# A change to a kernel

A Trainium2 kernel in Tile. Each change is traced through the code before it is run; then its result is given, and at the end why.

## The inputs

From the reference program:

~~~python
D_MODEL = 1024
BATCH = 1
SEQ = 256
DEPTH = 1
HEAD_DIM = 64
DIL_GROUPS = ((128, 1), (512, 4), (2048, 16))
A_HEADS_PER_GROUP = 4
A_HEADS = A_HEADS_PER_GROUP * len(DIL_GROUPS)
A_OUT = A_HEADS_PER_GROUP * HEAD_DIM
B_HEADS = 4
B_V_DIM = 2 * HEAD_DIM
B_OUT = B_HEADS * B_V_DIM
C_HEADS = 4
C_OUT = C_HEADS * HEAD_DIM
IDX_HEADS = 8
IDX_DIM = 64
TOPK_MAX = 256
D_FF = 2816
NUM_BUCKETS = 32
MAX_DISTANCE = 2048
BIAS_HEADS = A_HEADS + B_HEADS + C_HEADS
Q_BLOCK = 128
RMS_EPS = 1e-6
A_QKV_COLS = 3 * A_HEADS * HEAD_DIM
B_QK_COLS = 4 * B_HEADS * HEAD_DIM
B_V_COLS = B_HEADS * B_V_DIM
C_COLS = C_HEADS * HEAD_DIM + 2 * HEAD_DIM
IDX_COLS = IDX_HEADS * IDX_DIM + IDX_DIM + IDX_HEADS
GATE_COLS = 3 * D_MODEL
N_IN = A_QKV_COLS + B_QK_COLS + B_V_COLS + C_COLS + IDX_COLS + GATE_COLS
DEPTH_2 = 2
MEM_LEN = 256
MLA_HEADS = 8
MLA_NOPE = 64
MLA_ROPE = 32
MLA_V = 64
MLA_Q_RANK = 384
MLA_KV_RANK = 256
ROPE_BASE = 10000.0
NSA_HEADS = 8
NSA_KV_HEADS = 2
NSA_DH = 64
def setup_inputs(seed=0):
    out = dict(first_inputs(seed))
    for name, value in second_inputs(seed + 1).items():
        if name != "x":
            out[name + "_2"] = value
    return out
def setup_inputs(seed=0):
    import zlib
    import numpy as np
    out = dict(_drawn_inputs(seed))
    spreads = {}
    factors = {'diff_lambda': 6.145,
     'ffn2_norm': 3.001,
     'ln_in_g_2': 2.715,
     'ln_mem_g_2': 8.0,
     'ln_mem_b_2': 5.563,
     'mla_cq_g_2': 8.0,
     'mla_ckv_g_2': 8.0,
     'nsa_pe_k_2': 8.0,
     'nsa_w1_k_2': 3.304,
     'nsa_b1_k_2': 8.0,
     'nsa_w2_k_2': 3.446,
     'nsa_pe_v_2': 8.0,
     'nsa_b1_v_2': 8.0,
     'ffn_conv_b_2': 6.474}
    for name, (base, spread) in spreads.items():
        noise = np.random.default_rng([zlib.crc32(name.encode()), seed]).standard_normal(out[name].shape)
        drawn = base * np.exp(spread * noise) if base else spread * noise
        out[name] = __import__('jax').numpy.asarray(drawn.astype(out[name].dtype))
    for name, factor in factors.items():
        out[name] = (out[name] * factor).astype(out[name].dtype)
    return out
~~~

## The kernel

This version passes the check below. Parts that the changes do not touch are left out, as marked.

~~~python
import math
from contextlib import ExitStack
import numpy as np
import concourse.bacc as bacc
import concourse.bass as bass
import concourse.tile as tile
from concourse import bass_utils, mybir
F32 = mybir.dt.float32
F32R = mybir.dt.float32r
BF16 = mybir.dt.bfloat16
AF = mybir.ActivationFunctionType
ALU = mybir.AluOpType
AX = mybir.AxisListType.X
S = 256
D = 1024
DFF = 2816
NEG = -float(2.0 ** 100)
SENT = -3.0e38
ALPHA = 4.0 ** 0.25
DIL = ((128, 1), (512, 4), (2048, 16))
P = 128
NRAW, NSPLIT, NPT, CV = 2, 4, 4, 512
def cols(*rs):
    return np.concatenate([np.arange(a, b) for a, b in rs])
def weight_plan():
# ... lines 26 to 48 left out
    for l in range(2):
        L = str(l)
# ... lines 51 to 60 left out
        plan["up" + L] = ("ffn_w_up_2", l, [cols((j * P, j * P + P), (DFF + j * P, DFF + j * P + P)) for j in range(2, 22)], 8)
        plan["dn" + L] = ("ffn_w_down_2", l, [r(D)], 2)
    return plan
def pack_weight(inp, entry):
    src, layer, groups, kc = entry
    if isinstance(src, tuple):
        if src[0] == "|":
            w = np.concatenate([inp[s][layer] for s in src[1:]], axis=0)
        else:
            w = np.concatenate([inp[s][layer] for s in src], axis=1)
    else:
        w = inp[src][layer]
    nk = w.shape[0] // P
    flat, info = [], []
    off = 0
    for g in groups:
        wg = w[:, g].reshape(nk, P, len(g))
        for k in range(0, nk, kc):
            p = np.ascontiguousarray(wg[k:k + kc].transpose(1, 0, 2))
            n = p.shape[1] * p.shape[2]
            info.append((off, n, p.shape[2]))
            off += p.size
            flat.append(p.reshape(-1))
    return np.concatenate(flat), info
VEC = ["ffn1_norm", "mix_norm", "ffn2_norm", "ln_in_g_2", "ln_in_b_2", "ln_mem_g_2", "ln_mem_b_2"]
VEC_L = ["ln1_g_2", "ln1_b_2", "ln2_g_2", "ln2_b_2", "ln3_g_2", "ln3_b_2"]
def rel_bucket(dist):
    n = np.maximum(dist, 0)
    nf = np.maximum(n, 1).astype(np.float32)
    large = 16 + (np.log(nf / np.float32(16)) / np.float32(math.log(128)) * np.float32(16)).astype(np.int32)
    return np.where(n < 16, n, np.minimum(large, 31))
def shape_constants():
# ... lines 93 to 99 left out
    for g, (w, d) in enumerate(DIL + ((S, 1),)):
        ok = (dist >= 0) & (dist <= w) & (dist % d == 0)
        onehot[rel_bucket(dist)[ok], g, u[ok]] = 1.0
        neg[4 * g:4 * g + 4 if g < 3 else 20, ~ok] = NEG
    c["onehot"] = onehot
    c["uneg"] = neg
# ... lines 106 to 129 left out
    c["maskb"] = cm.astype(ml_dtypes.bfloat16)
    c["identb"] = np.eye(P).astype(ml_dtypes.bfloat16)
    return c
def pack(inp):
# ... lines 134 to 139 left out
    for l in range(2):
        rows += [inp[v][l] for v in VEC_L]
    arrays["vec"] = np.stack(rows)
    arrays["rel_bias"] = inp["rel_bias"]
    arrays["dlam"] = inp["diff_lambda"].reshape(1, 256)
# ... lines 145 to 165 left out
    arrays.update({"c_" + k: v for k, v in shape_constants().items()})
    return {k: np.ascontiguousarray(v) for k, v in arrays.items()}, where
class Kern:
    def __init__(self, tc, ctx, a, where):
        self.tc, self.nc, self.a, self.where = tc, tc.nc, a, where
        nc = self.nc
        pool = lambda n, b=1, **k: ctx.enter_context(tc.tile_pool(name=n, bufs=b, **k))
        self.cst = pool("cst")
        self.wp = pool("wp")
        self.act = pool("act")
        self.tmp = pool("tmp", 2)
        self.sm = pool("sm", 8)
        self.ps = pool("ps", 2, space=bass.MemoryType.PSUM)
        self.X = [self.act.tile([P, D], F32, name=f"X{t}") for t in range(2)]
        self.xT = [self.act.tile([P, 8, S], F32R, name="xT" + x) for x in "hl"]
        for t in range(2):
            nc.sync.dma_start(self.X[t], a["x"][t])
        self.ident = self.const("ident", [P, P], F32)
        self.identb = self.const("identb", [P, P], BF16)
        self.mhalf = self.cst.tile([P, 16], F32, name="mhalf")
        nc.vector.memset(self.mhalf, -0.5)
        self.deferred = []
        self.jobs = []
    def const(self, name, shape, dt, pool=None):
        t = (pool or self.cst).tile(shape, dt, name="c_" + name)
        self.nc.sync.dma_start(t, self.a["c_" + name])
        return t
    def acc(self, shape=(P, 512)):
        return self.ps.tile(list(shape), F32, name="acc", tag="acc", bufs=4)
    def mm(self, shape=(P, 512)):
        return self.ps.tile(list(shape), F32, name="mm", tag="mm", bufs=2)
    def tp(self, shape=(P, 512)):
        return self.ps.tile(list(shape), F32, name="tp", tag="tp", bufs=2)
    def small(self, n, name="sm"):
        return self.sm.tile([P, n], F32, name=name, tag=f"sm{n}")
    def later(self, f):
        if f is not None:
            self.deferred.append(f)
    def flush(self):
        fs, self.deferred = self.deferred, []
        for f in fs:
            f()
    def fill(self, n=1):
        for _ in range(n):
            if self.jobs:
                self.jobs.pop(0)()
    def weave(self, gens, fills=(), skew=0):
# ... lines 213 to 215 left out
        def stage(g):
            nonlocal done, used
            ok = next(g, None) is not None
            done += 1
            while used < len(fills) and used * total < done * len(fills):
                fills[used]()
                used += 1
            return ok
        for i in range(len(gens) + skew):
            if i < len(gens):
                stage(gens[i])
            if i >= skew:
                while stage(gens[i - skew]):
                    pass
        while used < len(fills):
            fills[used]()
            used += 1
    def piece(self, name, i, pool=None):
        nc = self.nc
        off, n, width = self.where[name][i]
        src = self.a["w_" + name]
        raw = self.wp.tile([P, 2048], F32, name="wraw", tag="wraw", bufs=NRAW)
        hi, lo = [(pool or self.wp).tile([P, 2048], F32R, name="w" + x, tag="w" + x, bufs=2 if pool else NSPLIT)
                  for x in ("hi", "lo")]
        nc.sync.dma_start(raw[:, :n], bass.AP(tensor=src.tensor, offset=src.offset + off, ap=[[n, P], [1, n]]))
        for j in range(0, n, CV):
            e = min(n, j + CV)
            self.split(hi[:, j:e], lo[:, j:e], raw[:, j:e])
        v = lambda z: z[:, :n].rearrange("p (c n) -> p c n", n=width)
        return v(hi), v(lo)
    def product(self, out, pairs, first=True, last=True):
        n = len(pairs)
        for i, (x, y) in enumerate(((0, 0), (0, 1), (1, 0))):
            for j, (L, R) in enumerate(pairs):
                self.nc.tensor.matmul(out, L[x], R[y], start=first and i == j == 0, stop=last and i == 2 and j == n - 1)
    def split(self, hi, lo, src):
        self.nc.scalar.activation(hi, src, AF.Copy)
        self.nc.vector.tensor_tensor(lo, src, hi, op=ALU.subtract)
    def gain(self, i):
        g = self.act.tile([P, D], F32, name="gain", tag="gain", bufs=2)
        v = self.a["vec"]
        self.nc.sync.dma_start(g, bass.AP(tensor=v.tensor, offset=v.offset + i * D, ap=[[0, P], [1, D]]))
        return g
    def power(self, src, scale, eps):
        n = src.shape[-1]
        v = self.small(n, "pv")
        self.nc.vector.tensor_scalar(v, src, scale, eps, op0=ALU.mult, op1=ALU.add)
        r = self.small(n, "pr")
        self.nc.gpsimd.tensor_tensor(r, v, self.mhalf[:, :n], op=ALU.pow)
        return r
    def rms_x(self, t, g):
        nc = self.nc
        xn = self.tmp.tile([P, D], F32, name="xn", tag="xn")
        ss = self.small(1, "ss")
        nc.scalar.activation(xn, self.X[t], AF.Square, accum_out=ss)
        r = self.power(ss, 1.0 / D, 1e-6)
        for j in range(2):
            sl = slice(j * 512, j * 512 + 512)
            nc.vector.scalar_tensor_tensor(xn[:, sl], self.X[t][:, sl], r, g[:, sl], op0=ALU.mult, op1=ALU.mult)
        return xn
    def layer_norm(self, x, g, b):
        nc = self.nc
        st = self.sm.tile([P, 2, 6], F32, name="st", tag="st")
        for j in range(2):
            nc.vector.bn_stats(st[:, j], x[:, j * 512:j * 512 + 512])
        mv = self.small(2, "mv")
        nc.vector.bn_aggr(mv, st)
        r = self.power(mv[:, 1:2], 1.0, 1e-5)
        for j in range(2):
            sl = slice(j * 512, j * 512 + 512)
            nc.vector.scalar_tensor_tensor(x[:, sl], x[:, sl], mv[:, 0:1], g[:, sl], op0=ALU.subtract, op1=ALU.mult)
            nc.vector.scalar_tensor_tensor(x[:, sl], x[:, sl], r, b[:, sl], op0=ALU.mult, op1=ALU.add)
        return x
    def transpose(self, src, n):
        p = self.tp((P, n, P))
        for c in range(n):
            self.nc.tensor.transpose(p[:, c], src[:, c * P:(c + 1) * P], self.ident)
        return p
    def to_xT(self, t, src, dst=None):
        hi, lo = self.half(dst or self.xT, t)
        for j in range(2):
            p = self.transpose(src[:, j * 512:j * 512 + 512], 4)
            self.split(hi[:, j * 4:j * 4 + 4], lo[:, j * 4:j * 4 + 4], p)
    def half(self, xT, t):
        return [z[:, :, t * P:t * P + P] for z in xT]
    def hand_over(self, srcs, fills=1, both=False):
        self.to_xT(0, srcs[0])
        self.fill(fills)
        if both:
            self.to_xT(1, srcs[1])
        else:
            self.later(lambda: self.to_xT(1, srcs[1]))
    def units(self, name, xT, evac, groups=None, kp=2, outer="g"):
        info = self.where[name]
        ws = {}
        def unit(g, t):
            for gg in ([g] if outer == "g" else range(len(info) // kp)):
                if gg not in ws:
                    ws[gg] = [self.piece(name, gg * kp + k) for k in range(kp)]
            w = ws[g]
            width = info[g * kp][2]
# ... lines 317 to 322 left out
            self.later(evac(g, t, ps[:, :width]))
        gs = range(len(info) // kp) if groups is None else groups
        order = [(g, t) for g in gs for t in range(2)] if outer == "g" else [(g, t) for t in range(2) for g in gs]
        return [lambda g=g, t=t: unit(g, t) for g, t in order]
    def unitsT(self, name, xT, evac, groups=None):
        def unit(g):
            w = self.piece(name, g)
            ps = self.mm((P, 2, S))
            for f in range(2):
                self.product(ps[:, f], [([z[:, k, f * P:f * P + P] for z in w], [z[:, k] for z in xT]) for k in range(8)])
            self.flush()
            self.later(evac(g, ps))
        return [lambda g=g: unit(g) for g in (range(len(self.where[name])) if groups is None else groups)]
    def run(self, us):
        for u in us:
            u()
    def down_units(self, name, hT, accs, wk):
        pieces = {}
        def run(t, i):
            if i not in pieces:
                pieces[i] = self.piece(name, i, wk)
            w = pieces[i]
            for n in range(2):
                self.product(accs[t][n], [(hT(t, i, c), [z[:, c, n * 512:n * 512 + 512] for z in w]) for c in range(2)],
                             i == 0, i == 10)
        return run
    def swiglu(self, f, wk, norm, extra={}):
        nc = self.nc
        accs = [[self.acc() for n in range(2)] for t in range(2)]
        H, W = {}, {}
        def up(t, i):
            if i not in W:
                W[i] = [self.piece(f + "_gu", i * 2 + k) for k in range(2)]
            w = W[i]
            ps = self.mm()
            for k in range(2):
                self.product(ps, [([z[:, 4 * k + c, t * P:t * P + P] for z in self.xT], [z[:, c] for z in w[k]])
                                  for c in range(4)], k == 0, k == 1)
            self.flush()
            th = wk.tile([P, 256], F32, name="th", tag="th")
            nc.scalar.activation(th, ps[:, :256], AF.Tanh, scale=0.5)
            h1 = wk.tile([P, 256], F32, name="h1", tag="h1")
            nc.vector.scalar_tensor_tensor(h1, th, 1.0, ps[:, :256], op0=ALU.add, op1=ALU.mult)
            h2 = wk.tile([P, 256], F32, name="h2", tag="h2")
            nc.vector.tensor_tensor(h2, h1, ps[:, 256:], op=ALU.mult)
            def turn():
                p = self.transpose(h2, 2)
                hh, hl = H[t, i] = [wk.tile([P, 2, P], F32R, name="h" + x, tag=f"h{x}{t}", bufs=3) for x in "hl"]
                self.split(hh, hl, p)
            self.later(turn)
        dn = self.down_units(f + "_dn", lambda t, i, c: [z[:, c] for z in H[t, i]], accs, wk)
        def resid(t):
            for n in range(2):
                sl = slice(n * 512, n * 512 + 512)
                nc.vector.scalar_tensor_tensor(self.X[t][:, sl], accs[t][n], 0.25, self.X[t][:, sl],
                                               op0=ALU.mult, op1=ALU.add)
            return norm(t)
        for i in range(11):
            up(0, i)
            up(1, i)
            if i in extra:
                extra[i]()
            if i:
                dn(0, i - 1)
                if i < 10:
                    dn(1, i - 1)
        self.flush()
        dn(0, 10)
        r0 = resid(0)
        dn(1, 9)
        dn(1, 10)
        return r0, resid(1)
    def softmax_rows(self, ps, n, p, sums):
        nc = self.nc
        nm = self.small(4, "nm")
        nc.vector.tensor_reduce(nm[:, :n], ps, axis=AX, op=ALU.max, negate=True)
        for h in range(n):
            nc.scalar.activation(p[:, h], ps[:, h], AF.Exp, bias=nm[:, h:h + 1], accum_out=sums[:, h:h + 1])
    def p_transposed(self, p, n, wk, on_act=False):
        nc = self.nc
        pt = wk.tile([P, 4, P], F32, name="pt", tag="pt", bufs=NPT)
        t = self.transpose(p, n)
        if on_act:
            nc.scalar.activation(pt[:, :n], t, AF.Copy)
        else:
            nc.vector.tensor_copy(pt[:, :n], t)
        return pt
    def qk_norm(self, ps, nh, wk):
        nc = self.nc
        q = wk.tile([P, 512], F32, name="qn", tag="w2k", bufs=4)
        w = q[:, :nh * 64].rearrange("p (h e) -> p h e", e=64)
        nc.scalar.activation(q[:, :nh * 64], ps, AF.Square)
        ss = self.small(8, "ss8")
        nc.vector.tensor_reduce(ss[:, :nh], w, axis=AX, op=ALU.add)
        r = self.power(ss[:, :nh], 1.0 / 64, 1e-6)
        nc.vector.tensor_tensor(w, ps.rearrange("p (h e) -> p h e", e=64), r[:, :, None].to_broadcast([P, nh, 64]),
                                op=ALU.mult)
        return q
    def bias_tables(self, wk):
        nc = self.nc
        rb = wk.tile([32, 20], F32, name="rb")
        nc.sync.dma_start(rb, self.a["rel_bias"])
        big = wk.tile([P, 8, 384], F32, name="big", tag="late")
        oh = big[:32, :4]
        nc.sync.dma_start(oh, self.a["c_onehot"])
        self.udram = self.tc.dram_tile([20, 384], F32, name="udram")
        for i, (lo, hi) in enumerate(((0, 4), (4, 8), (8, 12), (12, 20))):
            p = self.tp()
            nc.tensor.matmul(p[:hi - lo, :384], rb[:, lo:hi], oh[:, i], start=True, stop=True)
            u, n = big[:8, 4 + i % 2], big[:8, 6 + i % 2]
            nc.sync.dma_start(n[:hi - lo], self.a["c_uneg"][lo:hi])
            nc.vector.tensor_tensor(u[:hi - lo], p[:hi - lo, :384], n[:hi - lo], op=ALU.add)
            nc.sync.dma_start(self.udram[lo:hi], u[:hi - lo])
    def bias_load(self, wk, sets):
        nc = self.nc
        u = self.udram
        hi = wk.tile([P, 6, S], F32R, name="bhi", tag="bhi")
        lo = wk.tile([P, 6, S], F32R, name="blo", tag="blo")
        at = 0
        for first, step, n in sets:
            raw = self.tmp.tile([P, 4, S], F32, name="hraw", tag="xn")
            nc.sync.dma_start(raw[:, :n], bass.AP(tensor=u.tensor, offset=u.offset + first * 384,
                                                  ap=[[1, P], [step * 384, n], [1, S]]))
            self.split(hi[:, at:at + n], lo[:, at:at + n], raw[:, :n])
            at += n
        return hi, lo
    def bias_mm(self, ps, b):
        nc = self.nc
        nc.tensor.matmul(ps, self.flip, b[0], start=True, stop=False)
        nc.tensor.matmul(ps, self.flip, b[1], start=False, stop=False)
    def mixer_setup(self, wk):
        nc, a = self.nc, self.a
        flip = self.const("flip", [P, P], F32, wk)
        self.flip = wk.tile([P, P], F32R, name="flipr")
        nc.vector.tensor_copy(self.flip, flip)
        self.causal = self.const("causal", [P, S], F32, wk)
        qkg = self.qkg = wk.tile([P, 7], F32, name="qkg")
        nc.sync.dma_start(qkg, a["qkg"])
        nc.vector.tensor_scalar(qkg[:, 0:6:2], qkg[:, 0:6:2], 0.125, None, op0=ALU.mult)
        nc.vector.tensor_scalar(qkg[:, 6:7], qkg[:, 6:7], 0.8, None, op0=ALU.mult)
        dl = wk.tile([P, 512], F32, name="dl", tag="w2k", bufs=4)
        d = a["dlam"]
        nc.sync.dma_start(dl[:, :S], bass.AP(tensor=d.tensor, offset=d.offset, ap=[[0, P], [1, S]]))
        dp = dl[:, 256:384].rearrange("p (i e) -> p i e", i=2)
        dv = dl[:, :256].rearrange("p (i j e) -> p i j e", i=2, j=2)
        nc.vector.tensor_tensor(dp, dv[:, :, 0], dv[:, :, 1], op=ALU.mult)
        de = wk.tile([P, 2], F32, name="de")
        nc.vector.tensor_reduce(de, dp, axis=AX, op=ALU.add)
        nc.scalar.activation(de, de, AF.Exp)
        nlam = self.nlam = wk.tile([P, 1], F32, name="nlam")
# ... lines 473 to 475 left out
    def mixer(self, wk, norm):
        nc, a = self.nc, self.a
        xT, qkg = self.xT, None
        cb = wk.tile([P, 8, S], F32, name="cb", tag="cb")
        widx = wk.tile([P, 2, 8], F32, name="widx")
        va = wk.tile([P, 2, 768], F32, name="va")
        vb = wk.tile([P, 2, 512], F32, name="vb")
        vc = wk.tile([P, 2, 64], F32, name="vc")
        oa = wk.tile([P, 2, 256], F32, name="oa")
        oc = wk.tile([P, 2, 256], F32, name="oc")
        th = wk.tile([P, 2, 2 * D], F32, name="th")
        selb = [wk.tile([P, S], BF16, name=f"selb{t}") for t in range(2)]
        def scaled(dst, src, c):
            nc.scalar.activation(dst, src, AF.Identity, scale=self.qkg[:, c:c + 1])
        def ev_idx(g_, t, ps):
            q = wk.tile([P, 512], F32, name="qi", tag="w2k", bufs=4)
            nc.scalar.activation(q, ps, AF.Copy)
            def turn():
                p = self.transpose(q, 4)
                nc.vector.tensor_copy(cb[:, 0:4, t * P:t * P + P], p)
            return turn
        def ev_c(g_, t, ps):
            q = self.qk_norm(ps[:, :320], 5, wk)
            dup = wk.tile([P, 4, 64], F32, name="dup", tag="dup")
# ... lines 500 to 503 left out
            def turn():
                p = self.tp((P, 4, P))
                for c in range(2):
                    nc.tensor.transpose(p[:, c], q[:, c * P:c * P + P], self.ident)
                    nc.tensor.transpose(p[:, 2 + c], dup[:, 2 * c:2 * c + 2], self.ident)
                sl = slice(t * P, t * P + P)
                scaled(cb[:, 5:7, sl], p[:, 0:2], 4)
                scaled(cb[:, 7, sl], p[:, 2], 5)
                nc.vector.tensor_copy(cb[:, 4, sl], p[:, 3])
            return turn
        def ev_aqk(g_, t, ps):
            q = self.qk_norm(ps, 8, wk)
            def turn():
                p = self.transpose(q, 4)
                sl = slice(t * P, t * P + P)
                nq = min(max(6 - 4 * g_, 0), 4)
                if nq:
                    scaled(qka[:, g_ * 4:g_ * 4 + nq, sl], p[:, :nq], 0)
                if nq < 4:
                    nc.vector.tensor_scalar(qka[:, g_ * 4 + nq:g_ * 4 + 4, sl], p[:, nq:], self.qkg[:, 1:2], None,
                                            op0=ALU.mult)
            return turn
        def ev_v(g_, t, ps):
            dst = (va[:, t, :512], va[:, t, 512:], vb[:, t])[g_]
            nc.scalar.activation(dst, ps, AF.Copy)
        def nk(t):
            return (256, 0) if t else (128, 128)
        def index(t):
            n, c0 = nk(t)
            nh = 512 // n
            w = wk.tile([P, S], F32, name="sc", tag="sc", bufs=2)[:, :n]
            for k0 in range(0, 4, nh):
                pss = [self.acc((P, nh, n)) for i in range(2)]
                for c in range(nh):
                    for i in range(2):
                        h = slice(i * 64, i * 64 + 64)
                        nc.tensor.matmul(pss[i][:, c], cb[h, k0 + c, t * P:t * P + P], cb[h, 4, :n],
                                         start=True, stop=True)
                for i in range(2):
                    r = wk.tile([P, 512], F32, name="rl", tag="w2k", bufs=4).rearrange("p (c k) -> p c k", k=n)
                    nc.scalar.activation(r, pss[i], AF.Relu, scale=0.125 * 8 ** -0.5)
                    for c in range(nh):
                        k = 2 * (k0 + c) + i
                        nc.vector.scalar_tensor_tensor(w, r[:, c], widx[:, t, k:k + 1],
                                                       self.causal[:, c0:] if k == 0 else w, op0=ALU.mult, op1=ALU.add)
                yield 1
            for i in range(8):
# ... lines 551 to 554 left out
        def attend_c(t, bias):
            n, c0 = nk(t)
            pss = [self.acc((P, 2, n)) for i in range(2)]
            for i in range(2):
                self.bias_mm(pss[i], [b[:, i::2, c0:] for b in bias])
                for h in range(2):
                    nc.tensor.matmul(pss[i][:, h], self.identb, selb[t][:, :n], start=False, stop=False)
            for h in range(2):
                for i in range(2):
                    sl = slice(i * 64, i * 64 + 64)
                    nc.tensor.matmul(pss[i][:, h], cb[sl, 5 + h, t * P:t * P + P], cb[sl, 7, :n], start=False, stop=h == 1)
            pr, ris = [], []
            for i in range(2):
                p = wk.tile([P, 512], F32, name="pc", tag="w2k", bufs=4)
# ... lines 569 to 584 left out
        def attend_a(s0, t, bias):
            n, c0 = nk(t)
            banks = [(0, 2), (2, 3)] if t else [(0, 3)]
            pss = [[], []]
            for g0, g1 in banks:
                for i in range(2):
                    pss[i].append(self.acc((P, g1 - g0, n)))
                    self.bias_mm(pss[i][-1], [b[:, i, g0:g1, c0:] for b in bias])
                for gg in range(g0, g1):
                    for i in range(2):
                        sl = slice(i * 64, i * 64 + 64)
                        c = 2 * gg + s0 // 2
                        nc.tensor.matmul(pss[i][-1][:, gg - g0], qka[sl, c, t * P:t * P + P], qka[sl, 6 + c, :n],
                                         start=False, stop=gg == g1 - 1)
            prs, ris = [], []
            for i in range(2):
                pr = self.tmp.tile([P, D], F32, name="pa", tag="xn")
# ... lines 602 to 604 left out
                for b, f in enumerate(flat):
                    nc.vector.tensor_reduce(mx[:, b:b + 1], f, axis=AX, op=ALU.max, negate=True)
                if t:
                    nc.vector.tensor_tensor(mx[:, 0:1], mx[:, 0:1], mx[:, 1:2], op=ALU.min)
# ... lines 609 to 633 left out
        qka = wk.tile([P, 12, S], F32, name="qka", tag="late")
        idx[1]()
        self.run(self.units("in_c", xT, ev_c))
        fills = self.units("in_aqk", xT, ev_aqk) + self.units("in_v", xT, ev_v)
        self.run(fills[:2])
        self.weave([index(0), index(1)], fills[2:5])
        bias = [b[:, :4] for b in self.bias_load(wk, [(16, 1, 4)])]
        self.weave([attend_c(0, bias), attend_c(1, bias)], fills[5:])
        bt = wk.tile([P, 8, S], F32, name="bt", tag="cb")
        def ev_bqk(g_, t, ps):
            q = self.qk_norm(ps, 8, wk)
            def turn():
                p = self.transpose(q, 4)
                scaled(bt[:, g_ * 4:g_ * 4 + 4, t * P:t * P + P], p, 2 + g_)
            return turn
        late = {}
        def ev_gate(g_, t, ps):
            i, n = divmod(g_, 2)
            dst = late["y"][:, t, n * 512:n * 512 + 512] if i == 2 else th[:, t, i * D + n * 512:i * D + n * 512 + 512]
            nc.scalar.activation(dst, ps, AF.Tanh, scale=0.5)
        fills = self.units("in_bqk", xT, ev_bqk) + self.units("in_gate", xT, ev_gate)
# ... lines 655 to 659 left out
        l = wk.tile([P, 3 * D], F32, name="late", tag="late")
        ob = l[:, :D].rearrange("p (t c) -> p t c", t=2)
        y = late["y"] = l[:, D:].rearrange("p (t c) -> p t c", t=2)
        def attend_b(h0, t, bias):
# ... lines 664 to 675 left out
            for i in range(2):
                p = wk.tile([P, 512], F32, name="pb", tag="w2k", bufs=4)
# ... lines 678 to 696 left out
        def turn_ac(t):
            hi, lo = self.half(xT, t)
            p = self.tp((P, 4, P))
            for c in range(2):
                nc.tensor.transpose(p[:, c], oa[:, t, c * P:c * P + P], self.ident)
                nc.tensor.transpose(p[:, 2 + c], oc[:, t, c * P:c * P + P], self.ident)
            self.split(hi[:, 0:4], lo[:, 0:4], p)
# ... lines 704 to 717 left out
        def turn_b(t):
            hi, lo = self.half(xT, t)
            sq = wk.tile([P, 512], F32, name="sq", tag="w2k", bufs=4)
# ... lines 721 to 726 left out
            def turn():
                p = self.transpose(ob[:, t], 4)
                g = self.qkg[:, 6:7]
                nc.scalar.activation(hi[:, 4:8], p, AF.Identity, scale=g)
                nc.vector.scalar_tensor_tensor(lo[:, 4:8], p, g, hi[:, 4:8], op0=ALU.mult, op1=ALU.subtract)
# ... lines 732 to 735 left out
        def branch_b(n, t):
            if n not in wb:
                wb[n] = self.piece("br_b", n)
            yy = y[:, t, n * 512:n * 512 + 512]
            ps = self.mm()
            self.product(ps, [([z[:, 4 + c, t * P:t * P + P] for z in xT], [z[:, c] for z in wb[n]]) for c in range(4)])
            self.flush()
            b = th[:, t, D + n * 512:D + n * 512 + 512]
            nc.vector.scalar_tensor_tensor(b, b, 1.0, ps, op0=ALU.add, op1=ALU.mult)
            nc.vector.tensor_tensor(yy, yy, b, op=ALU.add)
# ... lines 746 to 756 left out
        def ev(n, t, ps):
            xs = self.X[t][:, n * 512:n * 512 + 512]
            nc.vector.scalar_tensor_tensor(xs, ps, 0.5, xs, op0=ALU.mult, op1=ALU.add)
            if n == 1:
                res.append(norm(t))
# ... lines 762 to 769 left out
    def out_norm(self, name, add, norm):
        res = []
        def ev(n, t, ps):
            add(t, n, ps, self.X[t][:, n * 512:n * 512 + 512])
            if n == 1:
                res.append(norm(t))
        self.run(self.units(name, self.xT, ev))
        return res
    def layer_params(self, l, wk):
        nc = self.nc
        lp = wk.tile([P, 263], F32, name="lp")
        nc.sync.dma_start(lp, self.a["lpar"][l][:, :263])
        self.cqg, self.ckvg, self.b1 = lp[:, 0:3], lp[:, 3:5], lp[:, 5:7]
        self.pe = lp[:, 7:71].rearrange("p (s h i) -> p s h i", s=2, h=2)
        self.w2k, self.w2v = lp[:, 71:199], lp[:, 199:263]
    def memory_units(self, l, memT, wk):
        nc = self.nc
        kv = self.kv[l] = self.tc.dram_tile([P, 8, 512], F32, name=f"kv{l}")
        def keep(i, ps):
            s = wk.tile([P, 512], F32, name="kvs", tag="kvs", bufs=2)
            nc.scalar.activation(s, ps, AF.Copy)
            nc.sync.dma_start(kv[:, i], s)
        us = self.unitsT(f"xk{l}", memT, lambda g, ps: keep(g, ps.rearrange("p f s -> p (f s)")))
        return us + self.units(f"xv{l}", memT, lambda g, t, ps: keep(4 + 2 * t + g, ps))
    def nsa_mla(self, l, wk, fills):
# ... lines 795 to 799 left out
        nqT = wk.tile([P, 4, S], F32, name="nqT")
        skT = [wk.tile([P, S], F32, name=f"skT{i}") for i in range(2)]
        sv = [wk.tile([P, 2, P], F32, name=f"sv{i}") for i in range(2)]
        cT = wk.tile([P, 2, 5, S], F32R, name="cT", tag="ct")
        cT = [cT[:, x] for x in range(2)]
        kr = wk.tile([P, 2, 32], F32, name="kr")
        gate = wk.tile([P, 2, 24], F32, name="gate")
        kc2 = wk.tile([P, 2, 2, 15, 16], F32, name="kc2", tag="kc")
        om = [self.tmp.tile([P, D], F32, name="om", tag="xn") for t in range(2)]
        def rotate(dst, src, t, nh):
            C = rope[:, t, None, 0:32].to_broadcast([P, nh, 32])
            m = wk.tile([P, 4, 32], F32, name="rot", tag="rot", bufs=2)[:, :nh]
            w = wk.tile([P, 4, 32], F32, name="rot2", tag="rot2", bufs=2)[:, :nh]
            nc.vector.tensor_tensor(w, src, C, op=ALU.mult)
            for i in range(2):
                sn = rope[:, t, None, 32 + i * 16:48 + i * 16].to_broadcast([P, nh, 16])
                nc.vector.tensor_tensor(m[:, :, i * 16:i * 16 + 16], src[:, :, 16 - i * 16:32 - i * 16], sn, op=ALU.mult)
            nc.vector.tensor_tensor(dst, w, m, op=ALU.add)
        def latent(t, ps, n, g, c0):
            q = wk.tile([P, 512], F32, name="lat", tag="w2k", bufs=4)
# ... lines 820 to 823 left out
            def turn():
                p = self.transpose(q, n)
                for c in range(n):
                    hi, lo = [z[:, c0 + c, t * P:t * P + P] for z in cT]
                    nc.scalar.activation(hi, p[:, c], AF.Identity, scale=g[:, c:c + 1])
                    nc.vector.scalar_tensor_tensor(lo, p[:, c], g[:, c:c + 1], hi, op0=ALU.mult, op1=ALU.subtract)
            return turn
        def ev_tok(g, t, ps):
            if g == 0:
                nc.scalar.activation(sv[0][:, t], ps[:, 384:512], AF.Copy)
                return latent(t, ps[:, :384], 3, self.cqg, 0)
            turn = latent(t, ps[:, :256], 2, self.ckvg, 3)
            nc.scalar.activation(sv[1][:, t], ps[:, 288:416], AF.Copy)
            nc.scalar.activation(gate[:, t], ps[:, 416:440], AF.Tanh, scale=0.5)
            rotate(kr[:, t:t + 1], ps[:, None, 256:288], t, 1)
            nc.vector.tensor_scalar(gate[:, t], gate[:, t], 0.5, 0.5, op0=ALU.mult, op1=ALU.add)
            return turn
# ... lines 841 to 855 left out
        def ev_uq(g, t, ps):
            if t == 0:
                qT[g] = wk.tile([96, 4, S], F32, name="qT", tag="qT")
            q = wk.tile([P, 4, 96], F32, name="q96", tag="q96", bufs=3)
# ... lines 860 to 862 left out
            def turn():
                p = self.tp((96, 4, P))
                for h in range(4):
                    nc.tensor.transpose(p[:, h], q[:, h], self.ident)
                nc.scalar.activation(qT[g][:, :, t * P:t * P + P], p, AF.Copy, scale=96 ** -0.5)
            return turn
        wkv = []
        def ukv(g, t):
            if not wkv:
                wkv.append(self.piece(f"ukv{l}", 0))
            w = wkv[0]
            if t == 0:
                kT[g] = wk.tile([96, 4, S], F32, name="kT", tag="kT")
                vm[g] = wk.tile([P, 2, 4, 64], F32, name="vm", tag="vm")
# ... lines 877 to 880 left out
            k = wk.tile([P, 4, 96], F32, name="k96", tag="q96", bufs=3)
# ... lines 882 to 885 left out
            def turn():
                p = self.tp((96, 4, P))
                for h in range(4):
                    nc.tensor.transpose(p[:, h], k[:, h], self.ident)
                nc.vector.tensor_copy(kT[g][:, :, t * P:t * P + P], p)
            self.later(turn)
        def pv(o, pt, nh, n, v):
            for h in range(nh):
                for k in range(n // P):
                    nc.tensor.matmul(o[:, h], pt[:, h * (n // P) + k], v(k, h), start=k == 0, stop=k == n // P - 1)
        def attend_mla(g, t, h0):
            n = 256 if t else 128
            nh = 512 // n
            ps = self.acc((P, nh, n))
            for h in range(nh):
                nc.tensor.matmul(ps[:, h], qT[g][:, h0 + h, t * P:t * P + P], kT[g][:, h0 + h, :n], start=True, stop=False)
                nc.tensor.matmul(ps[:, h, n - P:], self.identb, self.maskb[:, P:], start=False, stop=True)
            p = wk.tile([P, 512], F32, name="pm", tag="w2k", bufs=4)
            sums = self.small(4, "sums")
# ... lines 905 to 915 left out
        def weigh(t, o, f, r0, nh, first):
            dst = om[t][:, 512:].rearrange("p (g r e) -> p g r e", g=2, e=64)[:, :, r0:r0 + nh]
            fb = f[:, :, :, None].to_broadcast([P, 2, nh, 64])
            if first:
                nc.vector.tensor_tensor(dst, o, fb, op=ALU.mult)
            else:
                m = wk.tile([P, 512], F32, name="wo", tag="w2k", bufs=4)
                m = m[:, :nh * P].rearrange("p (g r e) -> p g r e", g=2, e=64)
                nc.vector.tensor_tensor(m, o, fb, op=ALU.mult)
                nc.gpsimd.tensor_tensor(dst, dst, m, op=ALU.add)
        def gates(t, b, r0, nh):
            return gate[:, t].rearrange("p (g r b) -> p b g r", g=2, b=3)[:, b, :, r0:r0 + nh]
        def attend_nsa(t, r0, b):
            n, c0 = (256, 0) if t else (128, 128)
            nh = 512 // n
            pss = [self.acc((P, nh, n)) for i in range(2)]
            for i in range(2):
                h0 = i * 4 + r0
                nc.tensor.matmul(pss[i], self.identb, self.alibi[:, h0:h0 + nh, c0:], start=True, stop=False)
            for h in range(nh):
                for i in range(2):
                    sl = slice(i * 64, i * 64 + 64)
                    nc.tensor.matmul(pss[i][:, h], nqT[sl, r0 + h, t * P:t * P + P], skT[b][sl, :n],
                                     start=False, stop=h == nh - 1)
            sums = self.small(8, "nsum")
            f = self.small(8, "fn")
            prs = []
            for i in range(2):
                p = wk.tile([P, 512], F32, name="pm", tag="w2k", bufs=4)
# ... lines 945 to 957 left out
        def compress():
            hid = wk.tile([P, 2, 2, 16], F32, name="hid")
            tmp = wk.tile([P, 2, 2, 16], F32, name="hidt")
            raw = wk.tile([32, 2, P], F32, name="hraw")
            nc.vector.memset(hid, 0.0)
            for s in range(2):
                w1 = self.wp.tile([P, 2048], F32, name="w1", tag="wraw", bufs=NRAW)
                nc.sync.dma_start(w1, a["w1"][2 * l + s])
                ps = self.tp((P, P))
                for i in range(16):
                    nc.tensor.matmul(ps[:30], kc2[:, s, :, :, i], w1[:, i * P:i * P + P], start=i == 0, stop=i == 15)
                nc.vector.tensor_copy(raw[:30, s], ps[:30])
            for s in range(2):
                ps = self.tp((P, 2, 15))
                nc.tensor.transpose(ps, raw[:30, s], self.ident[:30, :30])
                nc.scalar.activation(hid[:, s, :, 0:15], ps, AF.Identity, bias=self.b1[:, s:s + 1])
            c = math.sqrt(2.0 / math.pi)
# ... lines 975 to 981 left out
            ps = self.tp((P, 32))
            nc.tensor.matmul(ps, self.w2k, hid[:, 0], start=True, stop=True)
            kcmp = wk.tile([P, 2, 16], F32, name="kcmp")
            nc.vector.tensor_copy(kcmp, ps)
            rep = wk.tile([P, 2, 4, 16], F32, name="rep")
            nc.vector.tensor_copy(rep, hid[:, 1, :, None, :].to_broadcast([P, 2, 4, 16]))
            yield 1
            ps = self.tp((P, 64))
            nc.tensor.matmul(ps, rep, self.w2v, start=True, stop=True)
            vbd = wk.tile([P, 8, 64], F32, name="vbd", tag="kc")
            nc.vector.tensor_tensor(vbd, ps[:, None, :].to_broadcast([P, 8, 64]),
                                    self.misc[:, 2:10, None].to_broadcast([P, 8, 64]), op=ALU.mult)
            cmp["k"], cmp["v"] = kcmp, vbd
        def attend_cmp(t):
            kcmp, vbd = cmp["k"], cmp["v"]
            pss = [self.acc((P, 4, 16)) for i in range(2)]
            for i in range(2):
                nc.tensor.matmul(pss[i], self.identb, self.alicmp[:, t, 4 * i:4 * i + 4], start=True, stop=False)
            for r in range(4):
                for i in range(2):
                    sl = slice(i * 64, i * 64 + 64)
                    nc.tensor.matmul(pss[i][:, r], nqT[sl, r, t * P:t * P + P], kcmp[sl, i], start=False, stop=r == 3)
            nm = self.small(8, "nmc")
            p = wk.tile([P, 8, 16], F32, name="pcm", tag="pcm", bufs=2)
# ... lines 1006 to 1018 left out
            o = self.tp()
            nc.tensor.matmul(o, pt[:, 0], vbd, start=True, stop=True)
            weigh(t, o.rearrange("p (g r e) -> p g r e", g=2, e=64), f3, 0, 4, False)
        self.run(self.units(f"tok{l}", xT, ev_tok))
        fea = self.unitsT(f"fea{l}", xT, ev_fea)
        uq = self.units(f"uq{l}", cT, ev_uq, kp=1)
        self.run(fea)
        self.run(uq[:2])
        ukv(0, 0)
        ukv(0, 1)
# ... lines 1029 to 1031 left out
        self.weave([attend_nsa(1, 0, 0), attend_mla(0, 0, 0), compress(), attend_nsa(1, 2, 0), attend_mla(0, 1, 0),
                    attend_nsa(0, 0, 0), attend_mla(0, 1, 2)], fills[:half], skew=1)
        self.run(uq[2:])
        ukv(1, 0)
        ukv(1, 1)
# ... lines 1037 to 1040 left out
    def memory_attend(self, l, wk, fills):
        nc, xT = self.nc, self.xT
        kv = wk.tile([P, 8, 512], F32, name="kv")
        nc.sync.dma_start(kv, self.kv[l])
        kT = kv[:, :4].rearrange("p g (f s) -> p (g f) s", f=2)
        v = kv[:, 4:].rearrange("p (t g) n -> p t (g n)", t=2)
        qT = wk.tile([P, 8, S], F32, name="xqT")
        us = self.unitsT(f"xq{l}", xT, lambda g, ps: nc.scalar.activation(qT[:, 2 * g:2 * g + 2], ps, AF.Copy,
                                                                          scale=0.0625) and None)
        def attend(h0, t):
            ps = self.acc((P, 2, S))
            for h in range(2):
                for c in range(2):
                    k = 2 * (h0 + h) + c
                    nc.tensor.matmul(ps[:, h], qT[:, k, t * P:t * P + P], kT[:, k], start=c == 0, stop=c == 1)
            p = wk.tile([P, 2, S], F32, name="px", tag="w2k", bufs=4)
# ... lines 1057 to 1072 left out
            self.split(hi[:, h0 * 2:h0 * 2 + 4], lo[:, h0 * 2:h0 * 2 + 4], o)
        self.run(us[:3])
        self.weave([attend(0, 0), attend(0, 1), attend(2, 0), attend(2, 1)], us[3:] + list(fills), skew=1)
    def conv_ffn(self, l, cw, wk, norm):
        nc, xT = self.nc, self.xT
        accs = [[self.acc() for n in range(2)] for t in range(2)]
        H = {}
        def ev(j, ps):
            us = [wk.tile([P, S], F32, name=n, tag=n) for n in ("ug", "ua")]
# ... lines 1082 to 1090 left out
            th = wk.tile([P, S], F32, name="th", tag="th")
# ... lines 1092 to 1094 left out
            hh, hl = H[j] = [wk.tile([P, S], F32R, name="h" + x, tag="h" + x, bufs=6) for x in "hl"]
            nc.scalar.activation(hh, ua, AF.Copy)
            nc.gpsimd.tensor_tensor(hl, ua, hh, op=ALU.subtract)
        dn = self.down_units(f"dn{l}", lambda t, i, c: [z[:, t * P:t * P + P] for z in H[2 * i + c]], accs, wk)
        def resid(t):
            for n in range(2):
                xs = self.X[t][:, n * 512:n * 512 + 512]
                nc.vector.scalar_tensor_tensor(xs, xs, ALPHA, accs[t][n], op0=ALU.mult, op1=ALU.add)
            return norm(t)
        turned = [self.tp((P, 2, S)) for j in range(2)]
        def ev_x(g_, t, ps):
            u = wk.tile([P, 512], F32, name="ux", tag="ux")
            nc.scalar.activation(u, ps, AF.Copy)
            def turn():
                for j in range(2):
                    for f in range(2):
                        c = (2 * f + j) * P
                        nc.tensor.transpose(turned[j][:, f, t * P:t * P + P], u[:, c:c + P], self.ident)
                    if t == 1:
                        ev(j, turned[j])
            return turn
        up = self.unitsT(f"up{l}", xT, lambda g, ps: ev(g + 2, ps))
        self.run(self.units(f"ux{l}", xT, ev_x))
        for i in range(1, 11):
            up[2 * i - 2]()
            up[2 * i - 1]()
            if i > 1:
                dn(0, i - 2)
                dn(1, i - 2)
        dn(0, 9)
        dn(0, 10)
        r0 = resid(0)
        dn(1, 9)
        dn(1, 10)
        return r0, resid(1)
def deep(nc):
    return lambda t, n, ps, xs: nc.vector.scalar_tensor_tensor(xs, xs, ALPHA, ps, op0=ALU.mult, op1=ALU.add)
def program(tc, a, where, out, upto=99):
    nc = tc.nc
    with ExitStack() as ctx:
        K = Kern(tc, ctx, a, where)
        def rms(i):
            g = K.gain(i)
            return lambda t: K.rms_x(t, g)
        def ln(i):
            g, b = K.gain(i), K.gain(i + 1)
            return lambda t: K.layer_norm(K.X[t], g, b)
        def stop(n):
            if upto == n:
                K.flush()
                for t in range(2):
                    nc.sync.dma_start(out[t], K.X[t])
            return upto <= n
        g = K.gain(0)
        K.hand_over([K.rms_x(t, g) for t in range(2)])
        with tc.tile_pool(name="f1", bufs=2) as wk:
            K.hand_over(K.swiglu("ffn1", wk, rms(1)))
        if stop(1):
            return
        with tc.tile_pool(name="mx", bufs=1) as wk:
            K.hand_over(K.mixer(wk, rms(2)))
        if stop(2):
            return
        b2 = ctx.enter_context(tc.tile_pool(name="b2", bufs=1))
        K.rope = K.const("rope", [P, 2, 64], F32, b2)
        K.misc = K.const("misc", [P, 10], F32, b2)
        K.alibi = K.const("alibi", [P, 8, S], BF16, b2)
        K.alicmp = K.const("alicmp", [P, 2, 8, 16], BF16, b2)
        K.maskb = K.const("maskb", [P, S], BF16, b2)
        K.kv = {}
        memT = [b2.tile([P, 8, S], F32R, name="mT" + x) for x in "hl"]
        with tc.tile_pool(name="f2", bufs=2) as wk:
            g, b = K.gain(5), K.gain(6)
            extra = {}
            for t in range(2):
                m = K.tmp.tile([P, D], F32, name="mem", tag="xn")
                nc.sync.dma_start(m, a["mem"][t])
                extra[2 * t + 1] = lambda m=m: K.layer_norm(m, g, b)
                extra[2 * t + 2] = lambda t=t, m=m: K.to_xT(t, m, memT)
            mem = [K.memory_units(l, memT, b2) for l in range(2)]
            K.jobs = mem[0]
            if upto == 3:
                K.swiglu("ffn2", wk, lambda t: None, extra)
                stop(3)
                return
            K.hand_over(K.swiglu("ffn2", wk, ln(3), extra))
        if stop(4):
            return
        for l in range(2):
            with tc.tile_pool(name=f"nm{l}", bufs=1) as w:
                keep = 0 if l == 0 else 1
                fills = K.jobs[:len(K.jobs) - keep]
                K.jobs = K.jobs[len(fills):] or mem[1]
                om = K.nsa_mla(l, w, fills)
                K.to_xT(0, om[0])
                K.later(lambda: K.to_xT(1, om[1]))
                K.hand_over(K.out_norm(f"out{l}", deep(nc), ln(7 + 6 * l)), both=True)
            if stop(5 + 3 * l):
                return
            with tc.tile_pool(name=f"xa{l}", bufs=1) as w:
                K.memory_attend(l, w, [])
                K.hand_over(K.out_norm(f"xo{l}", deep(nc), ln(9 + 6 * l)))
            if stop(6 + 3 * l):
                return
            with tc.tile_pool(name=f"ff{l}", bufs=2) as w:
                cw = w.tile([P, 4, 44], F32, name="cw", bufs=1)
                nc.sync.dma_start(cw, a["lpar"][l][:, 263:439])
                nc.vector.tensor_scalar(cw[:, :, :22], cw[:, :, :22], 0.5, None, op0=ALU.mult)
                if l == 0:
                    K.hand_over(K.conv_ffn(l, cw, w, ln(11)))
                else:
                    norm = ln(17)
                    def last(t):
                        norm(t)
                        nc.sync.dma_start(out[t], K.X[t])
                    K.conv_ffn(l, cw, w, last)
            if l == 0 and stop(7):
                return
def build(arrays, where, upto=99):
    nc = bacc.Bacc("TRN2", target_bir_lowering=False, num_devices=1)
    a = {k: nc.dram_tensor(k, v.shape, mybir.dt.from_np(v.dtype), kind="ExternalInput").ap() for k, v in arrays.items()}
    out = nc.dram_tensor("out", (2, P, D), F32, kind="ExternalOutput").ap()
    with tile.TileContext(nc) as tc:
        program(tc, a, where, out, upto)
    return nc
def kernel(**inputs):
    inp = {k: np.asarray(v) for k, v in inputs.items()}
    arrays, where = pack(inp)
    nc = build(arrays, where)
    res = bass_utils.run_bass_kernel_spmd(nc, [arrays], core_ids=[0])
    return res.results[0]["out"].reshape(1, S, D)
~~~

## The check

Each version is built for the chip and then run in the instruction-level simulator with its race detector on. The run must end, and the outputs must be finite and agree with the reference within bounds. A version can fail by a data race, a semaphore race, a deadlock, NaN or inf, wrong values, a read of memory that it has not written, or a refusal by the build. The simulator fills memory that was never written with NaN and refuses most reads of bytes that still belong to an earlier tile. Tile gives a tile its slot at its first write; tiles of one tag take their slots in the order in which the code first writes them, while other ready work may be reordered; a deadlock over slots is found when the kernel is built. The race detector takes semaphore waits and drains, with what follows from them, as order. Queue order serves between TensorE's matmuls and transposes, except in the row-tile case below; on another engine it does not order a compute instruction's write after an earlier compute instruction's read, whatever the distance. It also counts as data races, when nothing orders them, two engines on one PSUM bank and 32-partition quadrant, reads included; two matmuls from different row tiles of one tiling mode into one bank and quadrant; and two Pool instructions in which different Q7 cores both read or both write the same 16 partitions, the cores being counted from each operand's start partition. A wait on an engine's compute instruction covers its earlier compute instructions. Most reads of SBUF or PSUM bytes last written under another tensor's name are refused, padding included.

## Change 1, to the kernel above

~~~diff
--- before.py
+++ after.py
@@ -1182,7 +1182,7 @@
             return
         for l in range(2):
             with tc.tile_pool(name=f"nm{l}", bufs=1) as w:
-                keep = 0 if l == 0 else 1
+                keep = 0 if l == 0 else 3
                 fills = K.jobs[:len(K.jobs) - keep]
                 K.jobs = K.jobs[len(fills):] or mem[1]
                 om = K.nsa_mla(l, w, fills)
~~~

### Trace

1. The diff has one hunk, in the layer loop of `program`: for `l == 1`, `keep` goes from 1 to 3. It alters the split of `K.jobs` into `fills` (given to `nsa_mla`) and the rest. The buffers written through those jobs are the DRAM tile `kv1` ([P, 8, 512]), staging tag `kvs` (2 bufs), the weight tags `wraw`, `whi`, `wlo`, and PSUM tag `mm`. No shape or tag changes.

2. What is one job list? `memory_units` returns `us + self.units(f"xv{l}", ...)`. The key part calls `keep(g, ...)`, and the value part calls `keep(4 + 2 * t + g, ps)`. `memory_attend` reads `kv[:, :4]` as keys with `f=2` and `kv[:, 4:]` as values with t = 0, 1 and g = 0, 1. Eight query/key feature tiles in pairs give four key units. Two value groups by two t give four value units. So each layer has eight jobs, and each writes exactly one slot of `kv` by `nc.sync.dma_start(kv[:, i], s)`. The order in `units` with `outer="g"` is (0,0), (0,1), (1,0), (1,1), so the slots run 0, 1, 2, 3, 4, 6, 5, 7.

3. Layer 0 by count. `K.jobs = mem[0]` holds 8. `K.hand_over(K.swiglu("ffn2", ...))` has `fills=1`, and `fill` pops one job, which leaves 7. At l = 0 `keep` is still 0, so `fills` has 7 and `K.jobs` becomes `[] or mem[1]`, which is 8 jobs. The tail of `nsa_mla` that uses `fills[half:]` is left out, but layer 0 is untouched by the hunk.

4. Between the layers, three `hand_over` calls pop from `mem[1]`: after `out0` (8 to 7), after `xo0` (7 to 6) and after `conv_ffn` of layer 0 (6 to 5). These run slots 0, 1 and 2. Entering l = 1, five jobs remain, for slots 3, 4, 6, 5, 7.

5. Before the change at l = 1: `fills = K.jobs[:4]`, slots 3, 4, 6, 5. One job is kept, slot 7, which the `fill(1)` in `K.hand_over(K.out_norm(...), both=True)` runs before `memory_attend`. All eight slots exist at the read. The count agrees with the constant 1.

6. After the change: `fills = K.jobs[:2]`, slots 3 and 4. The three kept are slots 6, 5, 7. The `hand_over` after `out1` pops one, slot 6. Two remain, slots 5 and 7, which are group 1 for t = 0 and t = 1.

7. Could anything else run those two before the read? `K.memory_attend(l, w, [])` gets an empty fills list. Its `us[3:] + list(fills)` therefore contains only query units. `flush` runs `self.deferred`, not `self.jobs`; moreover `keep` returns None and writes at once, so nothing of these jobs sits in the deferred list. No other printed caller pops jobs in that interval.

8. The read itself is `nc.sync.dma_start(kv, self.kv[l])`, the first statement of `memory_attend` after the tile is made. It copies all eight slots. `kv1` is its own `dram_tile`, made once in `memory_units`; slots 5 and 7 have had no writer. Tile can only order the load after writes traced earlier, and those two are not traced yet. The bytes are those of never-written memory, which the simulator fills with NaN.

9. Where does it go? `v = kv[:, 4:]` rearranged as `p t (g n)` puts slots 5 and 7 at columns 512 to 1023, for both key halves. `attend(2, 0)` and `attend(2, 1)` carry the later heads; the value lines are left out, but those columns are the later heads' values. NaN times any probability stays NaN.

10. The leftover jobs: `hand_over` after `xo1` pops slot 5, written after the load, a write after read that Tile orders. Slot 7 is never run, because the last `conv_ffn` has no `hand_over`. Neither repairs the read.

11. Other places: fewer weight pieces inside `nsa_mla` use the same tags in code order, and a new slot cycle is not likely. `weave` with fewer fills loses no generator stage in its printed part; `used < len(fills)` simply ends sooner. Space does not grow.

12. Weighing: the load of two unwritten slots is certain on every schedule and precedes any other candidate. The partly written DRAM tile has writers, so the build should accept it; the NaN fill then surfaces in the value product of layer 1's memory attention. The forecast is a failure by NaN, with a direct report of an unwritten read as the near alternative.

Verdict before the run: it produces NaN or inf (chance of passing: 3 in 100).

### Result

The version produced NaN or inf.

~~~text
NonfiniteError: kv1_4323 has 131072 nan elements, 25%
~~~

## Trying a fix

Steps 6 to 8 found it: slots 5 and 7 of `kv1` are unwritten at the load. They hold 128 * 2 * 512 = 131072 of 524288 elements, the reported 25%. The repair must run all three kept jobs before `memory_attend`, while keeping three.

~~~diff
--- before.py
+++ after.py
@@ -1189,5 +1189,5 @@
                 K.to_xT(0, om[0])
                 K.later(lambda: K.to_xT(1, om[1]))
-                K.hand_over(K.out_norm(f"out{l}", deep(nc), ln(7 + 6 * l)), both=True)
+                K.hand_over(K.out_norm(f"out{l}", deep(nc), ln(7 + 6 * l)), fills=keep or 1, both=True)
             if stop(5 + 3 * l):
                 return
~~~

Layer 1 now pops slots 6, 5 and 7 after `out1`, so all eight writes precede the load in the trace. Layer 0 still pops one. The weight pieces held from slot 4 to slot 6 were already held in the failing build, which got through; slots 5 and 7 add one pair in code order. No tile or pool grows. The remaining risk is a slot cycle or a fault hidden behind the NaN, and it looks small. Chance of passing: 93 in 100.

The patched version passed the check.

The pass confirms that running the three kept jobs before the load is enough; the patched version was not run on a chip. It is a cure: all eight slots are now written first, and `keep` stays at 3. Given up is any spreading of the last two jobs past that `hand_over`; the one after `xo1` finds an empty list. The printed code shows no other place to mend.

## Why change 1 failed

The deciding rules are the check's NaN fill of unwritten memory and, from the code, one slot per job. Before the change, `keep` was 1 for layer 1, so one pop in the `hand_over` after `out1` emptied the list ahead of `memory_attend`.

By the code a chip would be harmed too (not run): slot 5 is computed only after the load and slot 7 never, so half of the value columns would be whatever DRAM held.

The trace in hindsight. Step 6 decided it, resting on the counts of steps 2 to 4, which recount correctly.

A false step, 12: "the NaN fill then surfaces in the value product of layer 1's memory attention". The message names `kv1_4323` itself, before any product; step 8 had the place right.

Steps 3 and 11 lean on left-out lines of `nsa_mla` and `weave`, and step 9 on left-out value lines of `memory_attend`. The 25% fits exactly two missing slots, so no hidden call popped another job. The patched version passed, so no second fault lay behind this one.

To carry over. When a change moves a split point in a queue of deferred jobs, count the jobs popped by every caller up to the first read of what they write, and compare with the number of slots that read covers.
